# A change to a kernel

A Trainium2 kernel in Tile. Each change is traced through the code before it is run; then its result is given, and at the end why.

## The inputs

From the reference program:

~~~python
D_MODEL = 1024
BATCH = 1
SEQ = 256
DEPTH = 1
HEAD_DIM = 64
FOX_HEADS = 8
NSA_HEADS = 8
NSA_GROUPS = 2
NSA_HPG = NSA_HEADS // NSA_GROUPS
BRANCH_WIDTH = 512
N_BRANCH = 2
N_NSA_BRANCH = 3
ROPE_DIM = HEAD_DIM // 4
ROPE_THETA = 500000.0
Q_BLOCK = 128
CMP_LEN = 32
CMP_STRIDE = 16
CMP_HIDDEN = 2 * HEAD_DIM
SLC_LEN = 64
SLC_TOP = 16
WINDOW = 512
FORGET_BIAS_INIT = 4.0
FORCED_SCORE = 1e9
NEG_INF = -1e30
PEER_HEADS = 8
N_KEYS = 128
N_EXPERTS = N_KEYS * N_KEYS
PEER_QDIM = 256
PEER_TOPK = 16
PEER_CHUNK = 128
RMS_EPS = 1e-6
KV_WIDTH = NSA_GROUPS * HEAD_DIM
IN_SPLITS = (BRANCH_WIDTH, BRANCH_WIDTH, BRANCH_WIDTH, FOX_HEADS, BRANCH_WIDTH,
             KV_WIDTH, KV_WIDTH, KV_WIDTH, KV_WIDTH, KV_WIDTH, KV_WIDTH,
             NSA_HEADS * N_NSA_BRANCH, N_BRANCH * D_MODEL)
D_IN = sum(IN_SPLITS)
kernel_name = "fox_nsa_gated_hybrid_peer"
_drawn_inputs = setup_inputs
def setup_inputs(seed: int = 0) -> dict:
    key = jax.random.key(seed)
    ks = jax.random.split(key, 16)
    f32 = jnp.float32
    nrm = lambda k, shape, scale: scale * jax.random.normal(k, shape, f32)
    L = DEPTH
    return {
        "x": jax.random.normal(ks[0], (BATCH, SEQ, D_MODEL), f32),
        "norm_mix": 1.0 + nrm(ks[1], (L, D_MODEL), 0.02),
        "w_in": nrm(ks[2], (L, D_MODEL, D_IN), D_MODEL ** -0.5),
        "fox_f_bias": FORGET_BIAS_INIT + nrm(ks[3], (L, FOX_HEADS), 0.1),
        "nsa_cmp_pos": nrm(ks[4], (L, 2, CMP_LEN, HEAD_DIM), 0.02),
        "nsa_cmp_w1": nrm(ks[5], (L, 2, CMP_LEN * HEAD_DIM, CMP_HIDDEN), (CMP_LEN * HEAD_DIM) ** -0.5),
        "nsa_cmp_w2": nrm(ks[6], (L, 2, CMP_HIDDEN, HEAD_DIM), CMP_HIDDEN ** -0.5),
        "w_branch": nrm(ks[7], (L, N_BRANCH, BRANCH_WIDTH, D_MODEL), BRANCH_WIDTH ** -0.5),
        "w_out": nrm(ks[8], (L, D_MODEL, D_MODEL), D_MODEL ** -0.5),
        "norm_ffn": 1.0 + nrm(ks[9], (L, D_MODEL), 0.02),
        "peer_wq": nrm(ks[10], (L, D_MODEL, PEER_HEADS * PEER_QDIM), D_MODEL ** -0.5),
        "peer_subkeys": nrm(ks[11], (L, PEER_HEADS, 2, N_KEYS, PEER_QDIM // 2), (PEER_QDIM // 2) ** -0.5),
        "peer_u": nrm(ks[12], (L, N_EXPERTS, D_MODEL), D_MODEL ** -0.5),
        "peer_v": nrm(ks[13], (L, N_EXPERTS, D_MODEL), (PEER_HEADS * PEER_TOPK) ** -0.5),
        "norm_final": 1.0 + nrm(ks[14], (D_MODEL,), 0.02),
    }
def setup_inputs(seed=0):
    import zlib
    import numpy as np
    out = dict(_drawn_inputs(seed))
    spreads = {}
    factors = {'norm_mix': 7.955,
     'fox_f_bias': 51.147,
     'nsa_cmp_pos': 21.713,
     'norm_ffn': 43.76,
     'norm_final': 8.296}
    for name, (base, spread) in spreads.items():
        noise = np.random.default_rng([zlib.crc32(name.encode()), seed]).standard_normal(out[name].shape)
        drawn = base * np.exp(spread * noise) if base else spread * noise
        out[name] = __import__('jax').numpy.asarray(drawn.astype(out[name].dtype))
    for name, factor in factors.items():
        out[name] = (out[name] * factor).astype(out[name].dtype)
    return out
~~~

## The kernel

This version passes the check below. Parts that the changes do not touch are left out, as marked.

~~~python
from contextlib import ExitStack
import numpy as np
import concourse.bass as bass
import concourse.bacc as bacc
import concourse.tile as tile
from concourse import mybir
from concourse.bass_utils import run_bass_kernel_spmd
F32 = mybir.dt.float32
F32R = mybir.dt.float32r
BF = mybir.dt.bfloat16
F16 = mybir.dt.float16
U32 = mybir.dt.uint32
AF = mybir.ActivationFunctionType
OP = mybir.AluOpType
AX = mybir.AxisListType
PSUM = bass.MemoryType.PSUM
P = 128
T = 256
D = 1024
NC = D // P
H = 8
DH = 64
NCMP = 15
TOPK = 16
NEG = -1e30
# ... lines 26 to 32 stand in the diff
    ident = np.eye(P, dtype=f)
    rt = np.zeros((P, P), f)
    for b in (0, 64):
        for i in range(8):
# ... lines 37 to 50 left out
    cc, sc = table(np.concatenate([ends, ends]))
    tri = np.zeros((P, 2, T), f)
    for b in range(2):
        tri[:, b, :] = np.arange(T)[None, :] >= (b * P + np.arange(P))[:, None]
    q = np.arange(P)
# ... lines 56 to 62 stand in the diff
            vsel[r, r // 16] = 1.0
    n = np.arange(16)
    t = np.arange(T).reshape(2, P).T
    cm = ((n * 16 + 31)[None, None, :] <= t[:, :, None]) & (n < NCMP)[None, None, :]
# ... lines 67 to 69 left out
    ka = np.concatenate([rt, cc, sc, hsel, vsel, cm1.reshape(P, 32), cmn.reshape(P, 32), mask], 1)
    kb = np.concatenate([ct, st, tri.reshape(P, 2 * T)], 1)
    return {"k_id": ident, "k_a": ka, "k_b": kb, "k_io": io}
_KA = {}
# ... lines 74 to 76 left out
    _KA[_n] = (_o, _o + _w)
    _o += _w
_KAW = _o
def _layout(i):
# ... lines 81 to 88 left out
    o["g_last"] = np.asarray(i["norm_final"]).reshape(1, D)
    w = np.asarray(i["w_in"])[0]
    sizes = (512, 512, 512, 8, 512, 128, 128, 128, 128, 128, 128, 24, 2048)
    off = np.cumsum((0,) + sizes)
    part = {n: w[:, off[k]:off[k + 1]] for k, n in enumerate(
        ("fq", "fk", "fv", "f", "nq", "kc", "vc", "ksl", "vsl", "kwn", "vwn", "gate", "merge"))}
# ... lines 95 to 103 stand in the diff
    w2 = np.asarray(i["nsa_cmp_w2"])[0].transpose(1, 0, 2)
    o["w2"] = np.concatenate([w2, w2], 2)
    o["w_b"] = np.asarray(i["w_branch"])[0].reshape(2, 4, P, 8, P).transpose(2, 3, 0, 1, 4)
    o["w_o"] = blocks(np.asarray(i["w_out"])[0])
    o["w_q"] = blocks(np.asarray(i["peer_wq"])[0])
    o["sub"] = np.asarray(i["peer_subkeys"])[0].reshape(16, P, P).transpose(2, 0, 1)
# ... lines 110 to 112 left out
def body(tc, nc, a):
    top = ExitStack()
    top.enter_context(tc.manual_schedule())
    const = top.enter_context(tc.tile_pool(name="const", bufs=1))
    stream = top.enter_context(tc.tile_pool(name="stream", bufs=3))
    ps = top.enter_context(tc.tile_pool(name="ps", bufs=2, space=PSUM))
    PA = ExitStack()
    pa = PA.enter_context(tc.tile_pool(name="pa", bufs=1, side="right"))
    PM = ExitStack()
    p1 = PM.enter_context(tc.tile_pool(name="p1", bufs=1))
    wk = PM.enter_context(tc.tile_pool(name="wk", bufs=2))
    def dbg(name, t):
        if name in a:
            nc.gpsimd.dma_start(a[name], t)
    def bank(tag):
        return ps.tile([P, 512], F32, name=tag, tag=tag)
    def halves(t):
# ... lines 130 to 138 stand in the diff
    order += [a["w_o"][:, m] for m in range(8)] + [a["w_q"][:, m] for m in range(16)]
    order += [a["u_t"][k] for k in range(P)] + [a["v_n"][k] for k in range(P)]
    raws, parts, at = {}, {}, [0]
    def fetch(k):
        if k in raws or k >= len(order):
# ... lines 144 to 162 stand in the diff
        for f in todo:
            f()
    def slot(use, first=(), pre=()):
        k = at[0]
        fetch(k + 2)
        fetch(k + 3)
        for f in first:
            f()
        run(early)
        prepare(k + 2)
# ... lines 173 to 215 stand in the diff
    ah = const.tile([P, NC, T], F32R)
    al = const.tile([P, NC, T], F32R)
    bh = pa.tile([P, NC, T], F32R)
    bl = pa.tile([P, NC, T], F32R)
    def gain_split(src, c, g, hi, lo):
# ... lines 221 to 235 stand in the diff
        r = pool.tile([P, 2], F32, name="rr", bufs=1)
        nc.scalar.activation(r, v, AF.Sqrt)
        nc.vector.reciprocal(r, r)
        t = pool.tile([P, 2], F32, name="rt", bufs=1)
        nc.vector.tensor_tensor(t, r, r, OP.mult)
        nc.vector.tensor_tensor(t, t, v, OP.mult)
        nc.vector.tensor_scalar(t, t, -0.5, 1.5, OP.mult, OP.add)
        nc.vector.tensor_tensor(r, r, t, OP.mult)
        return r
    def spread(r, out):
        rb = bank("pO")
        for b in range(2):
            nc.tensor.transpose(rb[:, b * P:(b + 1) * P], r[:, b:b + 1].to_broadcast([P, P]), ident)
        nc.vector.tensor_copy(out, rb[:, :T])
    def block_t(out, w, h, l, n=NC, late=()):
        wh, wl = (v.rearrange("p (c m) -> p c m", m=P) for v in w)
        seq = [(v, c) for c in range(n) if c not in late for v in (0, 1)]
        seq += [(2, c) for c in range(n) if c not in late]
        seq += [(v, c) for c in late for v in (0, 1, 2)]
        for i, (v, c) in enumerate(seq):
            nc.tensor.matmul(out, (wl if v == 2 else wh)[:, c], (l if v == 1 else h)[:, c], start=(i == 0),
                             stop=(i == len(seq) - 1))
    def pair(evac, h, l, first=((), ()), pre=((), ()), last=(), to=early):
        box = []
        def use(hi, lo):
            j = len(box) and 1
            if not box:
                box.append(bank("pj"))
            block_t(box[0][:, j * T:(j + 1) * T], (hi, lo), h, l, late=last if j == 0 else ())
            box.append(0)
# ... lines 266 to 277 stand in the diff
        block_t(box[0][:, :T], (hi, lo), ah, al)
# ... lines 279 to 289 stand in the diff
    tri = halves(kb[:, 2 * T:])
    identb = p1.tile([P, P], BF)
    maskb = p1.tile([P, P], BF)
    sg = p1.tile([P, 8, 2, T], F32)
    w1 = sg.rearrange("p m n t -> p (m n t)").rearrange("p (j l m) -> p j l m", j=2, l=16)
    def start_tables():
        kraw = wk.tile([P, 2, T], F32, name="kraw", bufs=1)
        nc.vector.tensor_tensor(kraw, halves(box[0]), rs2, OP.mult)
        nc.gpsimd.dma_start(kcb[0:64, :, 0, :], kraw[0:64])
# ... lines 299 to 305 stand in the diff
        nc.vector.tensor_copy(identb, ident)
        nc.vector.tensor_copy(maskb, K["mask"])
    krope = p1.tile([P, 2, 2, T], F32)
    nqt = p1.tile([P, 4, T], F32)
    ropes = {}
    def rope_in(name, pj, scale):
        raw = wk.tile([P, 2, T], F32, name="ropein")
        nc.scalar.activation(raw, halves(pj), AF.Copy, scale=scale)
        ropes[name] = raw
    def rope(name, dst):
        raw = ropes[name]
        rp = bank("pS")
        nc.tensor.matmul(rp, K["rt"], flat(raw), start=True, stop=True)
        t = wk.tile([P, 2, T], F32, name="ropetmp", bufs=1)
        nc.vector.tensor_tensor(t, halves(rp), stab[:, None, :].to_broadcast([P, 2, T]), OP.mult)
        nc.vector.tensor_tensor(raw, raw, ctab[:, None, :].to_broadcast([P, 2, T]), OP.mult)
        nc.vector.tensor_tensor(dst, raw, t, OP.add)
    def swap():
# ... lines 324 to 327 left out
    def cmp_windows(j):
        win = wins[j] = wk.tile([P, 2, 8, 2, NCMP], F32, name="win")
        src = kcb[:, j].rearrange("p g (n l r) -> p g n l r", l=8, r=2)
        for hf in range(2):
            for g in range(2):
                nc.vector.tensor_tensor(
                    win[:, hf, :, g, :], src[:, g, hf:hf + NCMP, :, 0].rearrange("p n l -> p l n"),
                    pos[:, j, hf * 8:hf * 8 + 8, None].to_broadcast([P, 8, NCMP]), OP.add)
    def cmp_hidden(j):
        hp = bank("pS")
        for lp in range(16):
            nc.tensor.matmul(hp[:, :30], w1[:, j, lp], flat(wins[j][:, lp // 8, lp % 8]), start=(lp == 0),
                             stop=(lp == 15))
        ht[j] = wk.tile([P, 30], F32, name="ht")
        nc.scalar.activation(ht[j], hp[:, :30], AF.Gelu)
# ... lines 343 to 351 left out
        nc.vector.tensor_tensor(t, rp[:, :30], K["sc"], OP.mult)
        nc.vector.tensor_tensor(kc, kc, K["cc"], OP.mult)
# ... lines 354 to 357 left out
    def cmp_copies():
# ... lines 359 to 361 left out
    def cmp_values():
        vp = bank("pS")
        nc.tensor.matmul(vp[:, :DH], flat(hr), w2[:, 1, :DH], start=True, stop=True)
        vs = wk.tile([P, DH], F32, name="vs", bufs=1)
        nc.scalar.activation(vs, vp[:, :DH], AF.Copy)
        nc.vector.tensor_tensor(vbd, vs[:, None, :].to_broadcast([P, H, DH]),
# ... lines 368 to 409 stand in the diff
    sums = p1.tile([P, 3, 2, H], F32)
    facs = p1.tile([P, 3, 2, H], F32)
    fqt = p1.tile([P, 4, T], F32)
    fkt = p1.tile([P, 4, T], F32)
    class Head:
        def __init__(self, qt, kt, v, sums, obank, h, bias):
            self.a = qt, kt, v, sums, obank, h, bias
        def scores(self):
# ... lines 418 to 421 left out
            for b in range(2):
                o = S[:, 0:128] if b == 0 else S[:, 128:384]
                n = 128 * (b + 1)
                tb = slice(b * P, (b + 1) * P)
                if bias is not None:
                    nc.tensor.matmul(o, cleft[:, bias, tb], crt[:, :n], start=True, stop=False,
                                     skip_group_check=True)
# ... lines 429 to 504 left out
    def y_turn(n, q2):
        tp = bank("pT")
        for j in range(2):
            cc = q2 * 2 + j
            for b in range(2):
                nc.tensor.transpose(tp[:, j * T + b * P:j * T + (b + 1) * P], y[:, b, n, cc * P:(cc + 1) * P], ident)
        c0 = n * 4 + q2 * 2
        hv = flat(bh[:, c0:c0 + 2])
        nc.scalar.activation(hv, tp, AF.Copy)
        nc.vector.tensor_tensor(flat(bl[:, c0:c0 + 2]), tp, hv.bitcast(F32), OP.subtract)
    heads = []
    obs = [[], [], []]
    def kslice(br, g, h):
        par = h % 2
        return krope[64 * par:64 * par + 64, 0 if g == par else 1, br]
    for br in range(2):
        for h in range(H):
            g = h // 4
# ... lines 523 to 529 stand in the diff
    clock = [0]
    def get(k):
        return heads[k] if 0 <= k < len(heads) else None
    def turn():
        if get(clock[0] - 1):
            get(clock[0] - 1).turn()
    def tick():
        i = clock[0]
        clock[0] += 1
        if get(i - 2):
            get(i - 2).values()
# ... lines 541 to 580 stand in the diff
        return f
    def merge_evac(m):
# ... lines 583 to 616 stand in the diff
        def f(hi, lo):
            up = bank("pj")
            for n in (1, 0):
                s = slice(n * 512, n * 512 + 512)
                block_t(up[:, n * T:(n + 1) * T], (hi[:, s], lo[:, s]), bh[:, 4 * n:4 * n + 4],
                        bl[:, 4 * n:4 * n + 4], 4)
            def evac():
                t = wk.tile([P, 2, T], F32, name="mtmp")
                nc.vector.tensor_tensor(t, halves(up), sg[:, m], OP.mult)
                nc.vector.tensor_tensor(t[:, 0], t[:, 0], t[:, 1], OP.add)
                def parts():
                    nc.scalar.activation(ah[:, m], t[:, 0], AF.Copy)
                    nc.vector.tensor_tensor(al[:, m], t[:, 0], ah[:, m].bitcast(F32), OP.subtract)
                late.append(parts)
            early.append(evac)
        return f
    for m in range(8):
        slot(wb_use(m))
    def wo_evac(m):
        def f(pj):
            nc.vector.tensor_tensor(flat(x2t[:, 2 * m:2 * m + 2]), pj, flat(xt[:, 2 * m:2 * m + 2]), OP.add)
            def parts():
# ... lines 639 to 651 stand in the diff
        if m == 1:
# ... lines 653 to 659 stand in the diff
    rn2 = []
    def norm_chunk(c):
        h = sel.tile([P, T], F32, name="nh", bufs=1)
        nc.vector.scalar_tensor_tensor(h, x2t[:, c], gains[:, 8 + c:9 + c], rsb, OP.mult, OP.mult)
        nc.scalar.activation(ah[:, c], h, AF.Copy)
        nc.vector.tensor_tensor(al[:, c], h, ah[:, c].bitcast(F32), OP.subtract)
# ... lines 666 to 672 left out
    def top16(vals, idx, src):
        nc.vector.max(vals[:, 0:8], src)
        nc.vector.max_index(idx[:, 0:8], vals[:, 0:8], src)
        nc.vector.match_replace(src, vals[:, 0:8], src, -3.0e38)
        nc.vector.max(vals[:, 8:16], src)
        nc.vector.max_index(idx[:, 8:16], vals[:, 8:16], src)
    tv = [sel.tile([P, 8, 2, 16], F32, name=f"tv{b}") for b in range(2)]
    ti = [sel.tile([P, 8, 2, 16], U32, name=f"ti{b}") for b in range(2)]
    cv = [sel.tile([P, 8, 16], F32, name=f"cv{b}") for b in range(2)]
    cp = [sel.tile([P, 8, 16], U32, name=f"cp{b}") for b in range(2)]
    cd, wsm, ab, eq, ii = {}, {}, {}, {}, {}
    def rows(b, hp):
        top16(tv[b][:, hp // 2, hp % 2], ti[b][:, hp // 2, hp % 2], sc[:, b, hp])
    def cands(b):
        c = cd[b] = sc[:, 1, 0:7].rearrange("p a n -> p (a n)").rearrange("p (h k) -> p h k", h=8)
        v = tv[b]
        for a0, a1, nb, o in ((0, 4, 16, 0), (4, 16, 4, 64)):
            n = a1 - a0
            nc.vector.tensor_tensor(
                c[:, :, o:o + n * nb].rearrange("p h (a b) -> p h a b", b=nb),
                v[:, :, 0, a0:a1, None].to_broadcast([P, 8, n, nb]),
                v[:, :, 1, None, 0:nb].to_broadcast([P, 8, n, nb]), OP.add)
    def best(b, h):
        top16(cv[b][:, h], cp[b][:, h], cd[b][:, h])
    def soft(b):
        w = wsm[b] = sel.tile([P, 8, 16], F32, name="wsm")
        s = sel.tile([P, 8], F32, name="wsum")
        nc.vector.tensor_tensor(w, cv[b], cv[b][:, :, 0:1].to_broadcast([P, 8, 16]), OP.subtract)
        nc.scalar.activation(w, w, AF.Exp)
        nc.vector.tensor_reduce(s, w, AX.X, OP.add)
        nc.vector.reciprocal(s, s)
        nc.vector.tensor_tensor(w, w, s[:, :, None].to_broadcast([P, 8, 16]), OP.mult)
    def decode(b):
        def it(name, dt=U32):
            return sel.tile([P, 8, 16], dt, name=name)
        pos = cp[b]
        hi4, lo4, hi2, lo2 = it("hi4"), it("lo4"), it("hi2"), it("lo2")
        nc.vector.tensor_scalar(hi4, pos, 4, None, OP.logical_shift_right)
        nc.vector.tensor_scalar(lo4, pos, 15, None, OP.bitwise_and)
        nc.vector.tensor_scalar(hi2, pos, 2, None, OP.logical_shift_right)
        nc.vector.tensor_scalar(lo2, pos, 3, None, OP.bitwise_and)
        f = [it(f"f{k}", F32) for k in range(5)]
        for k, s in enumerate((hi4, lo4, hi2, lo2, pos)):
            nc.vector.tensor_copy(f[k], s)
        ge = it("ge", F32)
        nc.vector.tensor_scalar(ge, f[4], 64.0, None, OP.is_ge)
        res = []
        for k, (one, two, sh) in enumerate(((f[0], f[2], -12.0), (f[1], f[3], 0.0))):
            nc.vector.scalar_tensor_tensor(two, two, sh, one, OP.add, OP.subtract)
            nc.vector.tensor_tensor(two, two, ge, OP.mult)
            o = it(f"ab{k}", BF)
            nc.vector.tensor_tensor(o, one, two, OP.add)
            res.append(o)
        ab[b] = res
    def look_eq(b, k):
        e = eq[b, k] = sc[:, 0, 0:8].rearrange("p a n -> p (a n)").bitcast(BF).rearrange("p (h a k) -> p h a k", h=8, a=16)
        nc.vector.tensor_tensor(e, ab[b][k][:, :, None, :].to_broadcast([P, 8, 16, 16]),
                                io16[:, None].to_broadcast([P, 8, 16, 16]), OP.is_equal)
    def look_mul(b, k):
        tb = sel.tile([P, 8, 16], BF, name="tib")
        nc.vector.tensor_copy(tb, ti[b][:, :, k])
        e = eq[b, k]
        nc.vector.tensor_tensor(e, e, tb[:, :, :, None].to_broadcast([P, 8, 16, 16]), OP.mult)
    def look_sum(b, k):
        o = ii[b, k] = sel.tile([P, 8, 16], F32, name="idx", bufs=2)
        nc.vector.tensor_reduce(o, eq[b, k].rearrange("p h a k -> p h k a"), AX.X, OP.add)
    def tables(b):
        tp = bank("pO")
        for k, s in enumerate((wsm[b], ii[b, 0], ii[b, 1])):
            nc.tensor.transpose(tp[:, k * P:(k + 1) * P], flat(s), ident)
        tb = slice(b * P, (b + 1) * P)
        nc.vector.tensor_copy(i1t[:, tb], tp[:, P:2 * P])
        nc.vector.tensor_copy(i2t[:, tb], tp[:, 2 * P:3 * P])
        r = sel.tile([P, P], F32, name="wres")
        r2 = sel.tile([P, P], F32, name="wres2")
        nc.vector.tensor_scalar(r, tp[:, 0:P], WSCALE, None, OP.mult)
        nc.vector.tensor_copy(wt[:, 0, tb], r)
        nc.vector.tensor_tensor(r2, r, wt[:, 0, tb], OP.subtract)
        nc.vector.tensor_copy(wt[:, 1, tb], r2)
    steps = []
    for m in range(8):
        for b in range(2):
            for j in range(2):
                steps.append((1.05, rows, b, 2 * m + j))
    for b in range(2):
        steps.append((1.1, cands, b))
        steps += [(0.95, best, b, h) for h in range(8)]
        steps += [(0.8, soft, b), (2.2, decode, b)]
        for k in range(2):
            steps += [(1.2, look_eq, b, k), (2.3, look_mul, b, k), (2.2, look_sum, b, k)]
        if b == 1:
            steps.insert(len(steps) - 6, (1.0, tables, 0))
    steps += [(4.0, lambda: None), (1.0, tables, 1)]
    credit = [0.0]
    def advance(us):
        credit[0] += us
        while steps and steps[0][0] <= credit[0]:
            s = steps.pop(0)
            credit[0] -= s[0]
            s[1](*s[2:])
    subs, qs = {}, {}
    def sub_load(m):
        s = sel.tile([P, 256], F32, name="subr", bufs=3)
        nc.scalar.dma_start(s.rearrange("p (k n) -> p k n", k=2), a["sub"][:, 2 * m:2 * m + 2])
        hi = sel.tile([P, 256], F32R, name="subh", bufs=3)
        lo = sel.tile([P, 256], F32R, name="subl", bufs=3)
        subs[m] = s, hi, lo
    def sub_split(m):
        s, hi, lo = subs[m]
# ... lines 782 to 784 left out
        def f(pj):
            qh = sel.tile([P, 2, T], F32R, name="qh", bufs=2)
            ql = sel.tile([P, 2, T], F32R, name="ql", bufs=2)
            nc.scalar.activation(flat(qh), pj, AF.Copy)
            nc.vector.tensor_tensor(flat(ql), pj, flat(qh).bitcast(F32), OP.subtract)
            qs[m] = qh, ql
        return f
    def score(m):
# ... lines 793 to 795 left out
        for b in range(2):
            tb = slice(b * P, (b + 1) * P)
            for j in range(2):
                o = pss[:, (b * 2 + j) * P:(b * 2 + j + 1) * P]
                js = slice(j * P, (j + 1) * P)
                nc.tensor.matmul(o, qh[:, j, tb], sh[:, js], start=True, stop=False)
                nc.tensor.matmul(o, ql[:, j, tb], sh[:, js], start=False, stop=False)
                nc.tensor.matmul(o, qh[:, j, tb], sl[:, js], start=False, stop=True)
        def out():
            for b in range(2):
                nc.scalar.activation(sc[:, b, 2 * m:2 * m + 2, :], pss[:, b * 256:b * 256 + 256].rearrange(
# ... lines 807 to 814 stand in the diff
        nc.scalar.activation(io16, iot.rearrange("p (i t) -> p i t", t=TG)[:, 0:16, 0:1].to_broadcast([P, 16, 16]),
                             AF.Copy)
    sub_load(0)
    sub_load(1)
    for m in range(8):
        first, second = [], []
        if m == 0:
            second = [lambda: sub_split(0), begin_norm]
        else:
# ... lines 824 to 832 left out
            if m > 2:
                first.append(lambda: advance(1.0))
                second.append(lambda: advance(0.3))
        pair(q_evac(m), bh, bl, pre=(first, second), last=(6, 7) if m == 0 else (), to=late)
    dbg("d_x2", x2t)
    def u_evac(e):
        def f(pu):
            nc.scalar.activation(flat(G[e // 32][:, 2 * (e % 32):2 * (e % 32) + 2]), pu, AF.Gelu)
        return f
    for e in range(32):
        pre = ((), (lambda: score(7), io_tables) if e == 0 else ())
        go = (lambda: advance(PACE),)
        pair(u_evac(e), ah, al, (go, go), pre, to=late)
    dbg("d_sc", sc)
    assert not steps
    PA.close()
    PS.close()
    oh = top.enter_context(tc.tile_pool(name="oh", bufs=2, reuse_waits="tile"))
    G[1] = top.enter_context(tc.tile_pool(name="gb", bufs=1, reuse_waits="tile")).tile([P, 64, T], F32, name="G1")
# ... lines 852 to 882 left out
        first = ([lambda: weigh_hot(i + 1)] if i < 31 else [], [])
# ... lines 884 to 886 left out
    acc = [bank("pS"), bank("pS"), bank("pT"), bank("pT")]
# ... lines 888 to 896 left out
        def f(vh, vl):
            ch, cl = coefs.pop(k)
            last = k == P - 1
            for b in range(2):
                tb = slice(b * P, (b + 1) * P)
                for d in range(2):
                    ds = slice(d * 512, d * 512 + 512)
                    o = acc[2 * b + d]
                    nc.tensor.matmul(o, ch[:, tb], vh[:, ds], start=False, stop=False, skip_group_check=True)
                    nc.tensor.matmul(o, cl[:, tb], vh[:, ds], start=False, stop=False, skip_group_check=True)
                for d in range(2):
                    ds = slice(d * 512, d * 512 + 512)
                    nc.tensor.matmul(acc[2 * b + d], ch[:, tb], vl[:, ds], start=False, stop=last,
                                     skip_group_check=True)
# ... lines 911 to 920 left out
        first, pre = [], []
# ... lines 922 to 934 left out
    gf = stream.tile([P, D], F32, name="raw")
    nc.sync.dma_start(gf, a["g_last"].to_broadcast([P, D]))
    for b in range(2):
        yo = stream.tile([P, D], F32, name="raw")
        sq = oh.tile([P, 2], F32, name="lsq")
# ... lines 940 to 942 left out
        v = oh.tile([P, 1], F32, name="lv")
# ... lines 944 to 971 left out
~~~

## The check

Each version is built for the chip and then run in the instruction-level simulator with its race detector on. The run must end, and the outputs must be finite and agree with the reference within bounds. A version can fail by a data race, a semaphore race, a deadlock, NaN or inf, wrong values, a read of memory that it has not written, or a refusal by the build. The simulator fills memory that was never written with NaN and refuses most reads of bytes that still belong to an earlier tile. Tile gives a tile its slot at its first write; tiles of one tag take their slots in the order in which the code first writes them, while other ready work may be reordered; a deadlock over slots is found when the kernel is built. The race detector takes semaphore waits and drains, with what follows from them, as order. Queue order serves between TensorE's matmuls and transposes, except in the row-tile case below; on another engine it does not order a compute instruction's write after an earlier compute instruction's read, whatever the distance. It also counts as data races, when nothing orders them, two engines on one PSUM bank and 32-partition quadrant, reads included; two matmuls from different row tiles of one tiling mode into one bank and quadrant; and two Pool instructions in which different Q7 cores both read or both write the same 16 partitions, the cores being counted from each operand's start partition. A wait on an engine's compute instruction covers its earlier compute instructions. Most reads of SBUF or PSUM bytes last written under another tensor's name are refused, padding included.

## Change 1, to the kernel above

~~~diff
--- before.py
+++ after.py
@@ -26,7 +26,8 @@
 EPS = 1e-6
 CAND = 112
 TG = 8
-PACE = 1.35
+PACE = 1.25
+WARM = 10
 WSCALE = 32768.0
 def _constants():
     f = np.float32
@@ -56,7 +57,8 @@
     mask = np.where(q[None, :] <= q[:, None], 0.0, NEG).astype(f)
     hsel = np.zeros((P, H), f)
     hsel[:8] = np.eye(8)
-    hsel[32:40] = np.eye(8)
+    for r in (32, 64, 96):
+        hsel[r:r + 8] = np.eye(8)
     vsel = np.zeros((P, H), f)
     for r in range(P):
         if r % 16 < NCMP:
@@ -95,9 +97,8 @@
     o["w_t"] = blocks(np.concatenate([part[n] for n in ("kc", "vc", "ksl", "kwn", "nq", "fq", "fk")], 1))
     o["w_m"] = part["merge"].reshape(NC, P, 2, 8, P).transpose(1, 3, 2, 0, 4)
     o["w_fv"] = part["fv"].reshape(NC, P, 512).transpose(1, 0, 2)
-    o["w_sv"] = np.concatenate([part["vsl"], part["vwn"]], 1).reshape(NC, P, 256).transpose(1, 0, 2)
-    fg = np.concatenate([part["f"], part["gate"], np.zeros((D, 96), w.dtype)], 1)
-    o["w_fg"] = fg.reshape(NC, P, P).transpose(1, 0, 2)
+    o["w_sv"] = np.concatenate([part["vsl"], part["vwn"], part["f"], part["gate"]], 1).reshape(
+        NC, P, 288).transpose(1, 0, 2)
     o["f_bias"] = np.asarray(i["fox_f_bias"])
     o["pos"] = np.asarray(i["nsa_cmp_pos"])[0].reshape(2, 16, 2, 64).transpose(2, 3, 0, 1).reshape(P, 2, 16)
     o["w1"] = np.asarray(i["nsa_cmp_w1"])[0].reshape(2, 16, 2, 64, P).transpose(2, 3, 0, 1, 4).reshape(P, 2, 16, P)
@@ -130,9 +131,8 @@
         return t.rearrange("p (j t) -> p j t", j=2)
     def flat(t):
         return t.rearrange("p a b -> p (a b)")
-    order = [a["w_t"][:, k] for k in range(2)] + [a["w_fg"]] + [a["w_t"][:, k] for k in range(2, 8)]
-    order += [a["w_sv"][:, 4 * k:4 * k + 4] for k in range(2)]
-    order += [a["w_t"][:, k] for k in range(8, 16)]
+    order = [a["w_t"][:, k] for k in range(2)] + [a["w_sv"][:, c:min(c + 3, NC)] for c in (0, 3, 6)]
+    order += [a["w_t"][:, k] for k in range(2, 16)]
     order += [a["w_fv"][:, 2 * k:2 * k + 2] for k in range(4)]
     order += [a["w_m"][:, m, b] for m in range(8) for b in range(2)]
     order += [a["w_b"][:, m].rearrange("p n c d -> p (n c) d") for m in range(8)]
@@ -144,19 +144,25 @@
             return
         ap = order[k]
         t = stream.tile([P, D], F32, name="raw")
+        if len(ap.shape) == 3:
+            t = t[:, :ap.shape[1] * ap.shape[2]]
         raws[k] = t
         nc.sync.dma_start(t if len(ap.shape) == 2 else t.rearrange("p (a b) -> p a b", a=ap.shape[1]), ap)
+    def high(k, cuts=((0, D),)):
+        fetch(k)
+        n = raws[k].shape[1]
+        hi = stream.tile([P, D], F32R, name="whi")[:, :n]
+        lo = stream.tile([P, D], F32R, name="wlo")[:, :n]
+        parts[k] = hi, lo
+        return [lambda s=slice(u, min(v, n)): nc.scalar.activation(hi[:, s], raws[k][:, s], AF.Copy) for u, v in cuts]
+    def low(k):
+        hi, lo = parts[k]
+        nc.vector.tensor_tensor(lo, raws[k], hi.bitcast(F32), OP.subtract)
     def prepare(k):
-        if k in parts or k >= len(order):
-            return
-        fetch(k)
-        raw = raws[k]
-        hi = stream.tile([P, D], F32R, name="whi")
-        lo = stream.tile([P, D], F32R, name="wlo")
-        nc.scalar.activation(hi, raw, AF.Copy)
-        nc.vector.tensor_tensor(lo, raw, hi.bitcast(F32), OP.subtract)
-        parts[k] = hi, lo
-    early, late = [], []
+        if k not in parts and k < len(order):
+            high(k)[0]()
+            low(k)
+    early, late, after = [], [], []
     def run(fs):
         todo = fs[:]
         fs.clear()
@@ -173,43 +179,52 @@
         run(late)
         for f in pre:
             f()
+        run(after)
         use(*parts.pop(k))
         at[0] += 1
+    ones = const.tile([P, 1], F32)
+    junk = const.tile([P, 1], F32)
+    warm = pa.tile([P, 512], BF)
     xt = pa.tile([P, NC, T], F32)
     gains = const.tile([P, 16], F32)
     ident = const.tile([P, P], F32)
     nc.sync.dma_start(xt[:, 0:2], a["x_t"][:, 0:2])
     nc.scalar.dma_start(gains, a["gains"])
+    nc.vector.memset(warm, 0.0)
+    nc.vector.memset(ones, 1.0)
+    nc.scalar.activation(junk, ones, AF.Copy)
     fetch(0)
     nc.sync.dma_start(xt[:, 2:5], a["x_t"][:, 2:5])
     nc.sync.dma_start(xt[:, 5:8], a["x_t"][:, 5:8])
     fetch(1)
     fetch(2)
-    nc.gpsimd.dma_start(ident, a["k_id"])
-    ka = p1.tile([P, _KAW], F32)
-    nc.gpsimd.dma_start(ka, a["k_a"])
-    fb = p1.tile([P, 8], F32)
-    nc.gpsimd.dma_start(fb, a["f_bias"].to_broadcast([P, 8]))
-    kb = p1.tile([P, 4 * T], F32)
-    nc.gpsimd.dma_start(kb, a["k_b"])
-    w2 = p1.tile([P, 2, P], F32)
-    nc.gpsimd.dma_start(w2, a["w2"])
-    pos = p1.tile([P, 2, 16], F32)
-    nc.gpsimd.dma_start(pos, a["pos"])
-    K = {n: ka[:, s:e] for n, (s, e) in _KA.items()}
-    ones = const.tile([P, 1], F32)
-    nc.vector.memset(ones, 1.0)
+    wb = bank("pO")
+    for k in range(WARM):
+        nc.tensor.matmul(wb, warm[:, :P], warm, start=True, stop=True)
     kcb = wk.tile([P, 2, 2, T], F32, name="kcb", bufs=1)
     nc.gpsimd.memset(kcb[64:128, :, :, T - 1:T], 0.0)
     kbd = p1.tile([P, 2, 32], F32)
     nc.gpsimd.memset(kbd, 0.0)
-    lf = p1.tile([P, 2, 40], F32, name="lf")
+    nc.gpsimd.dma_start(ident, a["k_id"])
+    kb = p1.tile([P, 4 * T], F32)
+    nc.gpsimd.dma_start(kb, a["k_b"])
+    fb = p1.tile([P, 8], F32)
+    nc.gpsimd.dma_start(fb, a["f_bias"].to_broadcast([P, 8]))
+    ka = p1.tile([P, _KAW], F32)
+    nc.gpsimd.dma_start(ka, a["k_a"])
+    pos = p1.tile([P, 2, 16], F32)
+    nc.gpsimd.dma_start(pos, a["pos"])
+    w2 = p1.tile([P, 2, P], F32)
+    nc.gpsimd.dma_start(w2, a["w2"])
+    K = {n: ka[:, s:e] for n, (s, e) in _KA.items()}
+    lf = p1.tile([P, 2, P], F32, name="lf")
     nc.gpsimd.memset(lf, 0.0)
-    csb = p1.tile([96, T], F32, name="csb")
-    nc.gpsimd.memset(csb, 1.0)
-    crt = p1.tile([96, T], F32)
-    nc.gpsimd.memset(crt, 0.0)
-    nc.gpsimd.memset(crt[0:8], 1.0)
+    csb = p1.tile([P, T], F32R, name="csb")
+    crt = p1.tile([P, T], F32R, name="crt")
+    nc.gpsimd.memset(csb.bitcast(F32), 1.0)
+    nc.gpsimd.memset(crt.bitcast(F32), 0.0)
+    for r in (0, 32):
+        nc.gpsimd.memset(crt[r:r + 8].bitcast(F32), 1.0)
     hr = p1.tile([P, H, 16], F32)
     nc.gpsimd.memset(hr, 0.0)
     x2t = const.tile([P, NC, T], F32)
@@ -221,15 +236,14 @@
         gc = gains[:, g + c:g + c + 1]
         nc.scalar.activation(hi[:, c], src[:, c], AF.Copy, scale=gc)
         nc.vector.scalar_tensor_tensor(lo[:, c], src[:, c], gc, hi[:, c].bitcast(F32), OP.mult, OP.subtract)
-    def square(src, c, pool):
-        sq = pool.tile([P, T], F32, name="sq", bufs=4)
-        nc.scalar.activation(sq, src[:, c], AF.Square)
-        return sq
-    def square_sum(sqs, ss):
-        for c, sq in sqs:
-            for b in range(2):
-                nc.tensor.matmul(ss[:, b:b + 1], sq[:, b * P:(b + 1) * P], ones, start=(c == 0 and b == 0),
-                                 stop=(c == NC - 1), skip_group_check=True)
+    def square(src, c, pool, acc):
+        sq = pool.tile([P, T], F32, name="sq", bufs=3)
+        nc.scalar.activation(acc if c == 0 else sq, src[:, c], AF.Square)
+        if c:
+            nc.vector.tensor_tensor(acc, acc, sq, OP.add)
+    def square_sum(acc, ss):
+        for b in range(2):
+            nc.tensor.matmul(ss[:, b:b + 1], acc[:, b * P:(b + 1) * P], ones, start=True, stop=True)
     def rstd_of(ss, pool):
         v = pool.tile([P, 2], F32, name="rv", bufs=1)
         nc.vector.tensor_scalar(v, ss, 1.0 / D, EPS, OP.mult, OP.add)
@@ -266,12 +280,19 @@
         slot(use, first[0], pre[0])
         slot(use, first[1], pre[1])
         to.append(lambda: evac(box[0]))
+    sa1 = p1.tile([P, T], F32)
+    cut = high(0, ((0, 512), (512, D)))
     gain_split(xt, 0, 0, ah, al)
-    prepare(0)
-    for c in range(1, NC):
+    cut[0]()
+    gain_split(xt, 1, 0, ah, al)
+    cut[1]()
+    for c in range(2, 5):
         gain_split(xt, c, 0, ah, al)
-        if c == 5:
-            prepare(1)
+    square(xt, 0, wk, sa1)
+    low(0)
+    for c in range(5, NC):
+        gain_split(xt, c, 0, ah, al)
+    prepare(1)
     box = []
     def u0(hi, lo):
         box.append(bank("pj"))
@@ -279,11 +300,16 @@
     def u1(hi, lo):
         block_t(box[0][:, T:], (hi, lo), ah, al)
     slot(u0)
-    ss1 = bank("pO")
-    for c in range(NC):
-        square_sum([(c, square(xt, c, wk))], ss1)
+    for c in range(1, NC):
+        square(xt, c, wk, sa1)
     slot(u1)
-    rn1 = rstd_of(ss1[:, 0:2], p1)
+    rn = []
+    def first_norm():
+        ss1 = bank("pO")
+        square_sum(sa1, ss1)
+        rn.append(rstd_of(ss1[:, 0:2], p1))
+        rn.append(p1.tile([P, 2], F32, name="nrn"))
+        nc.vector.tensor_scalar(rn[1], rn[0], -1.0, None, OP.mult)
     rs = p1.tile([P, T], F32)
     rs2 = rs[:, None, :].to_broadcast([P, 2, T])
     ctab, stab = kb[:, :T], kb[:, T:2 * T]
@@ -299,7 +325,8 @@
         nc.gpsimd.dma_start(kcb[0:64, :, 1, :], kraw[64:128])
         nc.gpsimd.dma_start(kcb[64:128, :, 0, 0:T - 1], kraw[0:64, :, 1:T])
         nc.gpsimd.dma_start(kcb[64:128, :, 1, 0:T - 1], kraw[64:128, :, 1:T])
-        nc.gpsimd.dma_start(w1, a["w1"])
+        for j in range(2):
+            nc.gpsimd.dma_start(w1[:, j], a["w1"][:, j])
         nc.vector.tensor_tensor(ctab, ctab, rs, OP.mult)
         nc.vector.tensor_tensor(stab, stab, rs, OP.mult)
     def bf_tables():
@@ -368,42 +395,46 @@
                                 K["vsel"][:, :, None].to_broadcast([P, H, DH]), OP.mult)
     gate = p1.tile([P, 2, 8, 3], F32)
     z = p1.tile([P, 2, 8], F32)
-    cleft = p1.tile([96, H, T], F32)
-    zt = wk.tile([32, T], F32, name="zt", bufs=1)
-    def fg_gates():
-        fg = bank("pS")
+    cleft = p1.tile([P, H, T], F32R)
+    ea = p1.tile([P, 2, 8], F32, name="ea")
+    y1 = p1.tile([P, 2, 8], F32, name="y1")
+    ln = p1.tile([P, 2, 8], F32, name="ln")
+    yr = p1.tile([P, 2, 8], F32, name="yr")
+    def fg_exp(fg):
         for b in range(2):
-            nc.tensor.transpose(fg[:, b * 32:(b + 1) * 32], zt[:, b * P:(b + 1) * P], ident[0:32, 0:32])
-        for b in range(2):
-            nc.scalar.activation(gate[:, b], fg[:, b * 32 + 8:b * 32 + 32].rearrange("p (h k) -> p h k", k=3),
-                                 AF.Sigmoid, scale=rn1[:, b:b + 1])
-            nc.vector.scalar_tensor_tensor(z[:, b], fg[:, b * 32:b * 32 + 8], rn1[:, b:b + 1], fb, OP.mult, OP.add)
-        ea = p1.tile([P, 2, 8], F32, name="ea")
+            nc.vector.scalar_tensor_tensor(z[:, b], fg[b][:, 256:264], rn[0][:, b:b + 1], fb, OP.mult, OP.add)
+            nc.scalar.activation(gate[:, b], fg[b][:, 264:288].rearrange("p (h k) -> p h k", k=3), AF.Exp,
+                                 scale=rn[1][:, b:b + 1])
         nc.vector.scalar_tensor_tensor(ea, z, -1.0, z, OP.mult, OP.min)
         nc.scalar.activation(ea, ea, AF.Exp)
-        y1 = p1.tile([P, 2, 8], F32, name="y1")
+    def fg_ln():
         nc.vector.tensor_scalar(y1, ea, 1.0, None, OP.add)
-        ln = p1.tile([P, 2, 8], F32, name="ln")
         nc.scalar.activation(ln, y1, AF.Ln)
-        yr = p1.tile([P, 2, 8], F32, name="yr")
+        nc.vector.tensor_scalar(gate, gate, 1.0, None, OP.add)
+        nc.vector.reciprocal(gate, gate)
         nc.vector.tensor_scalar(yr, y1, -1.0, None, OP.add)
         nc.vector.tensor_tensor(ea, ea, yr, OP.subtract)
         nc.vector.reciprocal(yr, y1)
         nc.vector.tensor_tensor(ea, ea, yr, OP.mult)
         nc.vector.tensor_scalar(z, z, 0.0, None, OP.min)
+    def fg_logs():
         nc.vector.tensor_tensor(ln, ln, ea, OP.add)
-        nc.vector.tensor_tensor(lf[:, :, 0:8], z, ln, OP.subtract)
-        nc.vector.tensor_tensor(lf[:, :, 32:40], ln, z, OP.subtract)
+        for k in (0, 32):
+            nc.vector.tensor_tensor(lf[:, :, k:k + 8], z, ln, OP.subtract)
+            nc.vector.tensor_tensor(lf[:, :, k + 64:k + 72], ln, z, OP.subtract)
     def fg_sums():
         cps = bank("pS")
         for b in range(2):
-            nc.tensor.matmul(cps[0:40, :T], lf[:, b], tri[:, b], start=(b == 0), stop=(b == 1))
+            nc.tensor.matmul(cps[:, :T], lf[:, b], tri[:, b], start=(b == 0), stop=(b == 1))
+        hs = wk.tile([P, T], F32R, name="csh", bufs=1)
+        nc.scalar.activation(hs, cps[:, :T], AF.Copy)
         nc.scalar.activation(csb[0:8], cps[0:8, :T], AF.Copy)
-        nc.scalar.activation(crt[32:40], cps[32:40, :T], AF.Copy)
-    def fg_left():
-        for q in range(4):
-            nc.vector.tensor_tensor(cleft[:, 2 * q:2 * q + 2], csb[:, None, :].to_broadcast([96, 2, T]),
-                                    K["hsel"][0:96, 2 * q:2 * q + 2, None].to_broadcast([96, 2, T]), OP.mult)
+        nc.scalar.activation(crt[64:72], cps[64:72, :T], AF.Copy)
+        for t, r in ((csb, 32), (crt, 96)):
+            nc.vector.tensor_tensor(t[r:r + 8], cps[r:r + 8, :T], hs[r:r + 8].bitcast(F32), OP.subtract)
+    def fg_left(q):
+        nc.vector.tensor_tensor(cleft[:, 2 * q:2 * q + 2], csb.bitcast(F32)[:, None, :].to_broadcast([P, 2, T]),
+                                K["hsel"][:, 2 * q:2 * q + 2, None].to_broadcast([P, 2, T]), OP.mult)
     vf = p1.tile([P, 2, 512], F32)
     vsw = p1.tile([P, 2, 256], F32)
     y = p1.tile([P, 2, 2, 512], F32)
@@ -523,7 +554,6 @@
             r = slice(64 * (h % 2), 64 * (h % 2) + 64)
             vc = br * P + g * DH
             heads.append(Head(nqt[r, h // 2], kslice(br, g, h), vsw[:, :, vc:vc + DH], sums[:, br], obs[br], h, None))
-        heads.append(None)
     for h in range(H):
         r = slice(64 * (h % 2), 64 * (h % 2) + 64)
         heads.append(Head(fqt[r, h // 2], fkt[r, h // 2], vf[:, :, h * DH:(h + 1) * DH], sums[:, 2], obs[2], h, h))
@@ -541,40 +571,30 @@
         if get(i):
             get(i).scores()
         h = i - 2
-        if h in (7, 16, 25):
-            br = (7, 16, 25).index(h)
+        if h in (7, 15, 23):
+            br = h // 8
             for b in range(2):
-                late.append(lambda b=b: scaled(br, obs[br], b))
-    def natural(width, nblk, dst, first, pre):
+                after.append(lambda b=b: scaled(br, obs[br], b))
+    def natural(width, cuts, evac, first, pre, tag="pj"):
         acc = []
-        per = D // width
-        def use(k):
+        def use(c0, c1):
             def f(hi, lo):
                 if not acc:
-                    acc.extend([bank("pj"), bank("pj")])
+                    acc.extend([bank(tag), bank(tag)])
                 hv = hi.rearrange("p (c m) -> p c m", m=width)
                 lv = lo.rearrange("p (c m) -> p c m", m=width)
                 for b in range(2):
                     tb = slice(b * P, (b + 1) * P)
                     o = acc[b][:, :width]
-                    for c in range(per):
-                        cc = k * per + c
-                        nc.tensor.matmul(o, ah[:, cc, tb], hv[:, c], start=(cc == 0), stop=False)
-                        nc.tensor.matmul(o, al[:, cc, tb], hv[:, c], start=False, stop=False)
-                    for c in range(per):
-                        cc = k * per + c
-                        nc.tensor.matmul(o, ah[:, cc, tb], lv[:, c], start=False, stop=(cc == NC - 1))
+                    for c in range(c0, c1):
+                        nc.tensor.matmul(o, ah[:, c, tb], hv[:, c - c0], start=(c == 0), stop=False)
+                        nc.tensor.matmul(o, al[:, c, tb], hv[:, c - c0], start=False, stop=False)
+                    for c in range(c0, c1):
+                        nc.tensor.matmul(o, ah[:, c, tb], lv[:, c - c0], start=False, stop=(c == NC - 1))
             return f
-        for k in range(nblk):
-            slot(use(k), first(k), pre(k))
-        def evac():
-            for b in range(2):
-                nc.scalar.activation(dst[:, b], acc[b][:, :width], AF.Copy, scale=rn1[:, b:b + 1])
-        early.append(evac)
-    def fg_use(hi, lo):
-        o = bank("pj")
-        block_t(o[:, :T], (hi, lo), ah, al)
-        early.append(lambda: nc.scalar.activation(zt, o[0:32, :T], AF.Copy))
+        for k in range(len(cuts) - 1):
+            slot(use(cuts[k], cuts[k + 1]), first(k), pre(k))
+        early.append(lambda: evac(acc))
     def fox_evac(dst, m, scale):
         def f(pj):
             nc.vector.scalar_tensor_tensor(dst[:, 2 * m:2 * m + 2], halves(pj), scale, rs2, OP.mult, OP.mult)
@@ -583,34 +603,46 @@
         def f(pj):
             nc.vector.tensor_tensor(sg[:, m], halves(pj), rs2, OP.mult)
         return f
-    slot(fg_use, (), (lambda: spread(rn1, rs), start_tables))
-    pair(lambda pj: rope_in("k", pj, 1.0), ah, al, pre=((bf_tables,), (fg_gates,)))
-    pair(lambda pj: rope_in("q0", pj, 0.125), ah, al,
-         pre=((lambda: cmp_windows(0),), (lambda: rope("k", krope[:, 0]), swap, lambda: cmp_windows(1))))
-    pair(lambda pj: rope_in("q1", pj, 0.125), ah, al,
-         pre=((fg_sums, fg_left), (lambda: cmp_hidden(0), lambda: rope("q0", nqt[:, 0:2]))))
+    def value_evac(dst, width):
+        def f(acc):
+            for b in range(2):
+                nc.scalar.activation(dst[:, b], acc[b][:, :width], AF.Copy, scale=rn[0][:, b:b + 1])
+        return f
+    fg = []
+    def sv_evac(acc):
+        value_evac(vsw, 256)(acc)
+        fg.extend(acc)
+        after.append(lambda: fg_exp(fg))
     t1 = (turn,)
     t2 = (tick,)
-    natural(256, 2, vsw, lambda k: t1,
-            lambda k: ((lambda: cmp_hidden(1), tick), (tick, lambda: rope("q1", nqt[:, 2:4]), cmp_copies))[k])
-    dbg("d_gate", gate)
-    pair(fox_evac(fqt, 0, 0.125), ah, al, (t1, t1), ((cmp_keys, tick), (tick, cmp_keys_rope, cmp_values)))
-    pair(fox_evac(fqt, 1, 0.125), ah, al, (t1, t1), (t2, (tick, cmp_scores)))
-    pair(fox_evac(fkt, 0, 1.0), ah, al, (t1, t1), (t2, (tick, cmp_turn)))
-    pair(fox_evac(fkt, 1, 1.0), ah, al, (t1, t1), ((tick, cmp_out), t2))
-    natural(512, 4, vf, lambda k: t1, lambda k: t2)
+    natural(288, (0, 3, 6, 8), sv_evac, lambda k: (),
+            lambda k: ((first_norm,), (), (lambda: spread(rn[0], rs), start_tables))[k], "pT")
+    pair(lambda pj: rope_in("k", pj, 1.0), ah, al, pre=((bf_tables,), (fg_ln,)))
+    pair(lambda pj: rope_in("q0", pj, 0.125), ah, al,
+         pre=((fg_logs, lambda: cmp_windows(0)), (lambda: rope("k", krope[:, 0]), swap, lambda: cmp_windows(1))))
+    pair(lambda pj: rope_in("q1", pj, 0.125), ah, al,
+         pre=((fg_sums, lambda: cmp_hidden(0)), (lambda: cmp_hidden(1), lambda: rope("q0", nqt[:, 0:2]))))
+    lefts = [lambda q=q: fg_left(q) for q in range(4)]
+    pair(fox_evac(fqt, 0, 0.125), ah, al, (t1, t1),
+         ((cmp_keys, tick, cmp_copies), (tick, lambda: rope("q1", nqt[:, 2:4]))))
+    pair(fox_evac(fqt, 1, 0.125), ah, al, (t1, t1), ((cmp_keys_rope, tick), (cmp_values, tick)))
+    pair(fox_evac(fkt, 0, 1.0), ah, al, (t1, t1), ((tick, cmp_scores), (tick, lefts[0])))
+    pair(fox_evac(fkt, 1, 1.0), ah, al, (t1, t1), ((tick, cmp_turn, lefts[1]), (tick, cmp_out)))
+    natural(512, (0, 2, 4, 6, 8), value_evac(vf, 512), lambda k: t1,
+            lambda k: (t2, (tick, lefts[2]), (tick, lefts[3]), t2)[k])
     for m in range(8):
+        first = [t1, t1]
         pre = [[tick], [tick]]
         if m == 5:
             pre = [[tick, lambda: y_turn(1, 0)], [tick, lambda: y_turn(1, 1)]]
         if m == 7:
+            first = [(), ()]
             pre = [[], [lambda: y_turn(0, 0), lambda: y_turn(0, 1)]]
-            for q in range(8):
-                late.append(lambda q=q: nc.scalar.activation(sg[:, q], sg[:, q], AF.Sigmoid) if q < 7 else None)
-        pair(merge_evac(m), ah, al, (t1 if m < 7 else (), t1 if m < 7 else ()), pre)
+            for q in range(7):
+                late.append(lambda q=q: nc.scalar.activation(sg[:, q], sg[:, q], AF.Sigmoid))
+        pair(merge_evac(m), ah, al, first, pre)
     early.append(lambda: nc.scalar.activation(sg[:, 7], sg[:, 7], AF.Sigmoid))
     dbg("d_kbd", kbd)
-    dbg("d_c", csb[0:40])
     dbg("d_ynsa", y[:, :, 1])
     dbg("d_yfox", y[:, :, 0])
     def wb_use(m):
@@ -639,13 +671,10 @@
                 for c in (2 * m, 2 * m + 1):
                     gain_split(x2t, c, 8, bh, bl)
                 for c in (2 * m, 2 * m + 1):
-                    sqs.append((c, square(x2t, c, sel)))
+                    square(x2t, c, sel, sa2)
             late.append(parts)
         return f
-    sqs, ss2 = [], bank("pO")
-    def sum_squares():
-        square_sum(sqs[:2], ss2)
-        del sqs[:2]
+    sa2 = const.tile([P, T], F32)
     PS = ExitStack()
     sel = None
     for m in range(4):
@@ -653,7 +682,7 @@
             PM.close()
             ga = top.enter_context(tc.tile_pool(name="ga", bufs=1, reuse_waits="tile"))
             sel = PS.enter_context(tc.tile_pool(name="sel", bufs=1, reuse_waits="tile"))
-        pair(wo_evac(m), ah, al, pre=((), (sum_squares,)), last=(7,) if m == 0 else ())
+        pair(wo_evac(m), ah, al, last=(7,) if m == 0 else ())
     G = [ga.tile([P, 64, T], F32, name="G0"), None]
     sc = sel.tile([P, 2, 16, P], F32)
     rsb = sel.tile([P, T], F32)
@@ -807,8 +836,8 @@
                     "p (j n) -> p j n", j=2), AF.Copy, scale=rn2[0][:, b:b + 1])
         late.append(out)
     def begin_norm():
-        sum_squares()
-        sum_squares()
+        ss2 = bank("pO")
+        square_sum(sa2, ss2)
         rn2.append(rstd_of(ss2[:, 0:2], sel))
     def io_tables():
         nc.scalar.activation(io.rearrange("p i t -> p (i t)"), iot, AF.Copy)
~~~

### Trace

1. Hunks in order.
- `PACE` 1.35→1.25, new `WARM`.
- `hsel` gains eyes at rows 64 and 96.
- `w_fg` folds into `w_sv`, width 288; `order` is rebuilt.
- `fetch` slices 3-D loads; `prepare` splits into `high`/`low`; new list `after`.
- Setup adds `junk`, `warm` and ten warm matmuls in a `pO` bank; `lf`, `csb`, `crt` grow to 128 rows or columns, the last two F32R; Pool memsets move.
- `square` accumulates in `sa1`/`sa2`; `square_sum` becomes two matmuls.
- The prologue is reordered; `first_norm` is new; the `w1` load is split in two.
- Forget gates split into `fg_exp`, `fg_ln`, `fg_logs`, `fg_sums`, `fg_left(q)`; the gate uses Exp.
- The `None` heads go; `scaled` moves to `after`; `natural` takes cuts and a tag.
- The slot schedule is rewritten.
- The second norm uses `sa2` and a `pO` bank taken in `begin_norm`.

2. Does `assert not steps` survive the lower PACE? Costs: 32 × 1.05 = 33.6. Each b takes 1.1 + 7.6 + 0.8 + 2.2 + 11.4 = 23.1, so 46.2. Tables and the idle step take 1.0 + 4.0 + 1.0. Total 85.8. Credit: m = 3..7 gives 5 × 1.3 = 6.5, and 64 × 1.25 = 80, total 86.5. The remainder is 0.7, and `tables(1)` falls in the 64th call. The assert holds, narrowly.

3. Weight order against uses. Order: w_t0, w_t1, three sv pieces, w_t2..15, four fv. Uses: `u0`, `u1`, `natural(288)` three times, then pairs k (2,3), q0 (4,5), q1 (6,7), fq (8–11), fk (12–15), then fv. They match. Pieces hold 3×288 = 864, 864 and 576 floats, all under 1024, and `high` slices to `raws[k].shape[1]`. Every other visible 3-D load with printed shapes is 1024 wide. With c0 = 0, 3, 6 the index `c - c0` runs 0..2, 0..2, 0..1; start falls at c = 0 and stop at c = 7. 288 fp32 fit one bank.

4. Stream slots. Indices 0, 1, 2 are fetched first. Slot 0 fetches 3, which takes the raw slot of 0; `low(0)` is already emitted. Slot 1 prepares 3, which takes the whi slot of 0 after `u0`. No cycle.

5. PSUM tags. `box` from `u0` holds one pj bank until `start_tables`; the sv product sits in pT, so the next pj request takes the other buffer. pO runs `wb`, `ss1`, `rb`; nobody reads `wb`, but its last accessor is a matmul. The two `fg` banks in pT are last read by `fg_exp`, run from `after` in the first k slot, well before the first `turn` at fq0. No slot waits on code emitted after its requester.

6. Does `square_sum` lose column 0 when column 1 starts the bank again? The Trainium skill's PSUM page says a starting matmul clears the has-written bits over the bank, not the data, and neither column accumulates. Both sums stand. In `square`, c = 0 writes `acc` itself; the `sq` of that call is never written and so claims no slot. c = 1..7 add in turn. `sa2` follows the same order, and m = 3's `parts` run in the q slot before `begin_norm`.

7. Head clock. `heads` is now 0..23. fq0 takes i = 0,1; fq1 2,3; fk0 4,5; fk1 6,7; vf 8–11; merge m = 0 takes 12,13; m = 2 takes 16,17; m = 6 takes 24,25. Head 4 first reads `nqt[:, 2]` at i = 4; `rope("q1")` stands at the second fq0 slot. Values of h = 7 come at i = 9, and `run(after)` emits `scaled(0)` in that same slot, before i = 10 starts branch 1. So the lost gap is covered even with two pO banks. h = 15 at i = 17 precedes `y_turn(1)` in m = 5; h = 23 at i = 25 precedes `y_turn(0)` in m = 7. `turn` of 23 runs at the first m = 6 slot, before its values.

8. Compressed branch. Windows, hidden(0), hidden(1), keys, copies, keys_rope, values, scores, turn, out are emitted in that order, and `cmp_out` still precedes `scaled(0)`. The bodies of keys, copies and out are left out; their relative order stays usable on the printed lines.

9. Forget bias. `lf` columns 0–7 and 32–39 hold z − ln; 64–71 and 96–103 hold ln − z. After `fg_sums`, `csb[0:8]` is the rounded C and `csb[32:40]` the residue; `crt[64:72]` and `crt[96:104]` are the same for −C; `crt[0:8]` and `crt[32:40]` are 1. With `hsel` at 0, 32, 64, 96 the product is Ch + Cl − Ch' − Cl'. The remaining csb rows are 1 times zero in hsel, so nothing unwritten enters. The residue instruction has one PSUM and one SBUF input at equal starts, which is legal. Fox head 16 scores at i = 16; the last `fg_left` is at i = 10.

10. Gate overflow? The new gate is 1/(1 + exp(−r·x)). The norm gain near 8 gives logits of spread about 8, with extremes near 35; exp(35) is finite in fp32. `ea` still uses −|z|, so a bias near 204 gives 0. No inf.

11. Pool memsets of `crt`. `nc.gpsimd.memset(crt.bitcast(F32), 0.0)` covers 128 partitions, with core 2 on 32–47. `nc.gpsimd.memset(crt[r:r + 8].bitcast(F32), 1.0)` with r = 32 counts from its own start, so core 0 writes 32–39. This is a new write-after-write across Q7 cores; the old `crt[0:8]` stayed on core 0. The Trainium skill's GPSIMD page says consecutive Pool instructions are no barrier between cores and a wait on the producer's semaphore is needed. Does one exist? The code writes none by hand, but Tile tracks write-after-write on each tile and emits all semaphores; both writes name `crt`, with overlapping ranges. Whether it skips a same-engine pair cannot be read from these lines. This stays the main doubt, with a race as its outcome.

12. F32R operands written through a float32 view. 0.0 and 1.0 are exact, so the values are right. Whether the build demands a rounding producer for the matmul operand `crt` is not shown; the Trainium skill does not say.

13. Space. p1/wk add about 3 KiB (`sa1`, `csh`, `lf`) and lose about 2 (`zt`, one `sq`); `warm` and `sa2` add 1 KiB each while sel loses one `sq`. Growth is small and the total cannot be formed. References to `rn1`, `zt` and `w_fg` are gone from the printed lines.

14. Weighing: pacing, slots, head order, bias algebra and gate all close. What is left is possible rather than certain: the cross-core memset of `crt[32:40]`, then the F32R producer rule. The riskiest new access is that memset, answered by Tile's dependency tracking on the overlapping ranges of `crt`. The forecast is a pass, with a race as the likeliest alternative.

Verdict before the run: it passes the check (chance of passing: 67 in 100).

### Result

The version deadlocked.

~~~text
DeadlockException: Deadlock detected!
Tile wsm_5179 (needed by I-5181, InstTensorTensor from kernel.py::729) is waiting for a slot of tag 'wsm' (without tag= or offset=, a tile's tag is its name) of pool 'sel' (bufs=1); all of that tag's slots are held by wsm_4532.
Tile raw_5246 (needed by I-5247, InstDMACopy from kernel.py::150) is waiting for a slot of tag 'raw' (without tag= or offset=, a tile's tag is its name) of pool 'stream' (bufs=3); all of that tag's slots are held by raw_5135, raw_5172, raw_5214.
If the tiles on a line above must be live at the same time, raise bufs= for their tag or give some of them another tag.
  line 997, in kernel: with tile.TileContext(nc) as tc:
~~~

## Trying a fix

`wsm_5179` is the `wsm` tile of `soft(1)`; `wsm_4532` is that of `soft(0)`, last read by `tables(0)`. The list puts `tables(0)` behind `soft(1)` and `decode(1)`. Cumulative costs are 66.2 and 69.4; after 6.5 of earlier credit they fall due at u calls 45 and 47 with `PACE` 1.35, but 48 and 51 with 1.25. `prepare(k + 2)` covers two slots: the matmuls of slot 50 need a `lo` queued on Vector behind the blocked write, and the transposes of `tables(0)` stand behind those matmuls. The `raw` line follows from this. Lowering `PACE` set it off. The repair must emit the last read before the next write; moving `tables(0)` ahead of `soft(1)` does so at any pace and needs no extra buffer.

~~~diff
--- before.py
+++ after.py
@@ -791,5 +791,5 @@
             steps += [(1.2, look_eq, b, k), (2.3, look_mul, b, k), (2.2, look_sum, b, k)]
         if b == 1:
-            steps.insert(len(steps) - 6, (1.0, tables, 0))
+            steps.insert(len(steps) - 8, (1.0, tables, 0))
     steps += [(4.0, lambda: None), (1.0, tables, 1)]
     credit = [0.0]
~~~

Behind the insertion point stand `soft(1)`, `decode(1)` and six lookups, so eight is the right count. `tables(0)` now falls due at call 48 and `soft(1)` at 49; both index tables of b = 0 are finished long before. Total cost stays 85.8 against 86.5, so the assert holds, and no space is added. The remaining risks were hidden by the failed build: the Pool memset of `crt[32:40]` and the F32R operand filled through a float32 view. Chance of passing: 72 in 100.

The patched version passed the check.

The run confirms that the order of `soft(1)` and `tables(0)` was the fault, under the simulator only, since the patched version was not run on a chip. The patch cures it and keeps `PACE` at 1.25. It shortens the distance from the last `look_sum` of b = 0, due at call 41, to `tables(0)`, from ten calls to seven. "The repair must emit the last read before the next write" is too strong: `bufs=2` on the `wsm` tile, which the message offers, should also end the wait, for 512 bytes more per partition where the pool has room; that repair was not run.

## Why change 1 failed

The deciding rule is the message's: a tile's first write waits until a slot of its tag is released, and with one slot that means after the previous tile's last access, here its last read in `tables(0)`. A reader emitted later is harmless only while everything queued ahead of it can run without the blocked write. Before the change the gap of two calls stayed within the two slots whose weight parts were already prepared. That queue order holds here is likely, inferred from the message.

The trace in hindsight. Step 2 is where the cause slipped by. It recounted `PACE` only against `assert not steps`, reaching a correct 85.8 against 86.5, and asked which call a step lands in only for `tables(1)`. Step 5 then closed with "No slot waits on code emitted after its requester", which is false beyond the PSUM tags it looked at. The `steps.insert` line, the absent `bufs` on the `wsm` tile and `prepare(k + 2)` were printed, and dividing 59.7 and 62.9 by 1.25 gives the calls.

Step 4's "No cycle" followed only the first stream slots, with no stalled VectorE queue. Step 14's claim that pacing and slots "all close" repeats the same gap and is false.

The doubts of steps 11 and 12 proved no faults under this check: the patched version leaves the `crt` memsets and their float32 views as they were, and it passed.

To carry over. When a change alters the pace of work interleaved with a prefetched stream, recompute the call in which each one-slot tile is rewritten and in which its previous tile is last read. If the rewrite comes first, compare the gap with how many slots are already prepared.
